# A change to a kernel

A Trainium2 kernel in Tile. Each change is traced through the code before it is run; then its result is given, and at the end why.

## The inputs

From the reference program:

~~~python
D_MODEL = 2048
BATCH = 1
SEQ = 128
DEPTH = 1
DEC_BATCH = 1
DEC_SEQ = 256
PAST_LEN = 128
GRID_W = 64
N_HEADS = D_MODEL // 256
HEAD_DIM = 128
ATT_W = N_HEADS * HEAD_DIM
MAX_KH = 8
KW = 16
QB = 16
KSPAN = QB + KW
N_QBLK = GRID_W // QB
Q_BLOCK = 128
FNET_GROUPS = 4
FNET_GDIM = D_MODEL // 16
FNET_W = FNET_GROUPS * FNET_GDIM
HY_W = D_MODEL // 4
HYENA_ORDER = 2
FILTER_EMB = 33
FILTER_FF = 64
MIN_DECAY = math.log(1e-2) / 1.5
MAX_DECAY = math.log(1e-2) / 0.3
W_MIX = ATT_W + FNET_W + HY_W
OFF_Q = 0
OFF_K = OFF_Q + ATT_W
OFF_V = OFF_K + ATT_W
OFF_GA = OFF_V + ATT_W
OFF_UB = OFF_GA + ATT_W
OFF_GB = OFF_UB + FNET_W
OFF_HC = OFF_GB + FNET_W
OFF_GC = OFF_HC + 3 * HY_W
OFF_MG = OFF_GC + HY_W
N_IN = OFF_MG + 3 * D_MODEL
EPS = 1e-6
NEG = -1e30
kernel_name = 'hybrid_natten_fnet_hyena_dit_step'
_drawn_inputs = setup_inputs
def setup_inputs(seed: int = 0) -> dict:
    key = jax.random.key(seed)
    ks = jax.random.split(key, 24)
    nrm = jax.random.normal
    f32 = jnp.float32
    return {
        'x_prompt': nrm(ks[0], (BATCH, SEQ, D_MODEL), f32),
        'x_sample': nrm(ks[1], (DEC_BATCH, DEC_SEQ, D_MODEL), f32),
        'cache_k': nrm(ks[2], (DEC_BATCH, DEPTH, PAST_LEN, N_HEADS, HEAD_DIM), f32),
        'cache_v': nrm(ks[3], (DEC_BATCH, DEPTH, PAST_LEN, N_HEADS, HEAD_DIM), f32),
        'c': nrm(ks[4], (DEC_BATCH, D_MODEL), f32),
        'c_ctx': nrm(ks[5], (D_MODEL,), f32),
        'norm_g': 1.0 + 0.01 * nrm(ks[6], (DEPTH, D_MODEL), f32),
        'w_ada': nrm(ks[7], (DEPTH, D_MODEL, 3 * D_MODEL), f32) * D_MODEL ** -0.5,
        'b_ada': 0.02 * nrm(ks[8], (DEPTH, 3 * D_MODEL), f32),
        'w_in': nrm(ks[9], (DEPTH, D_MODEL, N_IN), f32) * D_MODEL ** -0.5,
        'q_norm_g': 1.0 + 0.01 * nrm(ks[10], (DEPTH, HEAD_DIM), f32),
        'k_norm_g': 1.0 + 0.01 * nrm(ks[11], (DEPTH, HEAD_DIM), f32),
        'rpb': 0.1 * nrm(ks[12], (DEPTH, N_HEADS, 2 * MAX_KH - 1, 2 * KW - 1), f32),
        'conv_w': nrm(ks[13], (DEPTH, 3, 3 * HY_W), f32) * 3 ** -0.5,
        'conv_b': 0.02 * nrm(ks[14], (DEPTH, 3 * HY_W), f32),
        'f_w1': nrm(ks[15], (DEPTH, FILTER_EMB, FILTER_FF), f32) * FILTER_EMB ** -0.5,
        'f_b1': 0.1 * nrm(ks[16], (DEPTH, FILTER_FF), f32),
        'f_freq': 1.0 + 0.01 * nrm(ks[17], (DEPTH, FILTER_FF), f32),
        'f_w2': nrm(ks[18], (DEPTH, FILTER_FF, FILTER_FF), f32) * FILTER_FF ** -0.5,
        'f_b2': 0.1 * nrm(ks[19], (DEPTH, FILTER_FF), f32),
        'f_w3': nrm(ks[20], (DEPTH, FILTER_FF, HYENA_ORDER * 2 * HY_W), f32) * FILTER_FF ** -0.5,
        'hy_bias': 0.5 * nrm(ks[21], (DEPTH, HYENA_ORDER, HY_W), f32),
        'w_br': nrm(ks[22], (DEPTH, W_MIX, D_MODEL), f32) * ATT_W ** -0.5,
        'w_out': nrm(ks[23], (DEPTH, D_MODEL, D_MODEL), f32) * D_MODEL ** -0.5,
    }
def setup_inputs(seed=0):
    import zlib
    import numpy as np
    out = dict(_drawn_inputs(seed))
    spreads = {}
    factors = {'cache_k': 19.197,
     'norm_g': 6.245,
     'b_ada': 2.699,
     'q_norm_g': 64.0,
     'k_norm_g': 27.076,
     'rpb': 52.583,
     'conv_b': 8.0,
     'f_freq': 8.0,
     'cache_v': 8.0}
    for name, (base, spread) in spreads.items():
        noise = np.random.default_rng([zlib.crc32(name.encode()), seed]).standard_normal(out[name].shape)
        drawn = base * np.exp(spread * noise) if base else spread * noise
        out[name] = __import__('jax').numpy.asarray(drawn.astype(out[name].dtype))
    for name, factor in factors.items():
        out[name] = (out[name] * factor).astype(out[name].dtype)
    return out
~~~

## The kernel

This version passes the check below. Parts that the changes do not touch are left out, as marked.

~~~python
import math
from contextlib import ExitStack
import numpy as np
import concourse.bass as bass
import concourse.tile as tile
from concourse import mybir
from concourse._compat import with_exitstack
F32 = mybir.dt.float32
F32R = mybir.dt.float32r
I32 = mybir.dt.int32
AF = mybir.ActivationFunctionType
ALU = mybir.AluOpType
AX = mybir.AxisListType
PSUM = bass.MemoryType.PSUM
P = 128
D = 2048
CTX = 128
LAT = 256
TOK = CTX + LAT
NT = TOK // P
KT = D // P
GW = 64
HEADS = 8
DH = 128
HH = HEADS // 2
ATT = HEADS * DH
FW = 512
HW = 512
KWIN = 16
RPB_H = 15 * 31
EPS = 1e-6
QSCALE = DH ** -0.5
OFF_K = ATT
OFF_V = 2 * ATT
OFF_GA = 3 * ATT
OFF_UB = 4 * ATT
OFF_GB = OFF_UB + FW
OFF_HC = OFF_GB + FW
OFF_GC = OFF_HC + 3 * HW
OFF_MG = OFF_GC + HW
MAGIC = 12582912.0
TWO_PI_1 = 6.28125
TWO_PI_2 = 2.0 * math.pi - TWO_PI_1
LATENT, CONTEXT = 0, 1
Y_READY = ("ya0", "ya1", "yb", "yc")
LSL = slice(CTX, TOK)
CSL = slice(0, CTX)
# ... lines 48 to 94 left out
ADA = ((0, 256, -KT, 0), (256, 256, 0.1, 0.5), (512, 512, 4, 0.6), (1024, 512, 13, 1), (1536, 512, 27, 1))
BRANCHES = ((2, (6, 7)), (1, (4, 5)), (0, (0, 1, 2, 3)))
GROUPS = ((0, (0,)), (1, (1,)), (2, (2, 3)), (3, (4, 5)), (4, (6, 7)))
UB_EARLY, UB_LATE = (0, 1), (2, 3, 4, 5, 6, 7)
BLOB = (("fwde", 256), ("fwdo", 256), ("inve", 256), ("invo", 256), ("fnetl", 516), ("fnetc", 130), ("chan", 256))
N_FWD = 512
# ... lines 101 to 113 left out
class Weave:
    DMA_LATENCY = 2.2
    def __init__(self):
        self.t = 0.0
        self.dma = 12.5
        self.flows = []
        self.events = {}
        self.steps = 0
    def load(self, took):
        self.dma = max(self.dma, self.t) + took
        return self.dma + self.DMA_LATENCY
    def spawn(self, prio, gen):
        f = [prio, gen, self.t, None]
        self.flows.append(f)
        self.advance(f)
    def signal(self, name):
        self.events[name] = self.t
    def advance(self, f):
        try:
            f[3] = next(f[1])
        except StopIteration:
            self.flows.remove(f)
    def start(self, f):
        q = f[3]
        if q["pace"] > self.steps:
            return None
        at = max(f[2] + q["lat"], q["at"])
        for e in q["after"]:
            if e not in self.events:
                return None
            at = max(at, self.events[e] + q["wait"])
        return at
# ... lines 146 to 160 left out
def step(pe, lat=0.0, after=(), wait=0.0, pace=0, count=0, at=0.0):
    return dict(pe=pe, lat=lat, after=after, wait=wait, pace=pace, count=count, at=at)
MM4 = 0.86
MM3 = 0.65
MM2 = 0.44
TR = 0.11
LOAD = 1.42
X_AT = (5.5, 7.2, 8.9, 10.7, 12.4, 14.1)
PAIR = 4.15
@with_exitstack
def hybrid_block(ctx: ExitStack, tc: tile.TileContext, a: dict):
    nc = tc.nc
    const = ctx.enter_context(tc.tile_pool(name="const", bufs=1))
    big = ctx.enter_context(tc.tile_pool(name="big", bufs=1))
    stage = ctx.enter_context(tc.tile_pool(name="stage", bufs=1))
    work = ctx.enter_context(tc.tile_pool(name="work", bufs=1))
    W = Weave()
    ps_acc = ctx.enter_context(tc.tile_pool(name="ps_acc", bufs=5, space=PSUM))
    ps_aux = ctx.enter_context(tc.tile_pool(name="ps_aux", bufs=3, space=PSUM))
    N_BIG, N_W, N_HI, N_LO, N_AHEAD = 21, 4, 2, 2, 3
    phases = []
    def open_pool(name):
        phases.append(tc.tile_pool(name=name, bufs=1))
        return phases[-1].__enter__()
    def close_pool():
        phases.pop().__exit__(None, None, None)
# ... lines 187 to 189 left out
    N_ADA = 4
    def s6(shape, dt, name):
        return big.tile(shape, dt, tag="s6", name=name, bufs=N_BIG)
    def tmp(name, shape=None, dt=F32):
        return work.tile(shape or [P, 512], dt, tag="tmp", name=name, bufs=6)
    def acc():
        return ps_acc.tile([P, 512], F32, tag="acc", name="acc")
    def aux():
        return ps_aux.tile([P, 512], F32, tag="aux", name="aux")
    def mm(out, lhsT, rhs, start=True, stop=True):
        nc.tensor.matmul(out, lhsT, rhs, start=start, stop=stop)
    def mm3(out, lh, ll, rh, rl, start, stop):
        mm(out, lh, rh, start, False)
        mm(out, lh, rl, False, False)
        mm(out, ll, rh, False, stop)
    w_in = a["w_in"][0]
# ... lines 206 to 209 left out
    first = const.tile([P, 139 + P], F32, name="first")
# ... lines 211 to 216 left out
    blob = hyc.tile([P, nmat], F32, name="blob")
    fw3 = [s6([P, 1024], F32, "fw3") for _ in range(2)]
    win = s6([P, NT, HW], F32, "win")
    def filter_constants(*which):
        for n in which:
            W.load((1, 1, 1.5, 0.5)[n] * LOAD)
            if n < 2:
                nc.sync.dma_start(out=fw3[n], in_=a["f_w3"][:, 1024 * n:1024 * n + 1024])
            elif n == 2:
                nc.sync.dma_start(out=win, in_=a["win"])
            else:
                nc.sync.dma_start(out=blob[:, 0:N_FWD], in_=a["blob"][:, 0:N_FWD])
    mats = {}
    c0 = 0
# ... lines 231 to 233 left out
    def mat(n, q):
        return mats[n].rearrange("p (q c) -> p q c", q=q)
    fwde, fwdo, inve, invo = mat("fwde", 2), mat("fwdo", 2), mat("inve", 2), mat("invo", 2)
    fnetl, fnetc, chan = mat("fnetl", 2), mat("fnetc", 1), mat("chan", 2)
    ident_r = const.tile([P, P], F32R, name="ident_r")
    nc.scalar.copy(out=ident_r, in_=ident)
    def keep_warm():
        mm(aux()[:, 0:P], ident, ident)
    def bcast_row(out, row, hi, lo):
        pick = ident_r[:, row:row + 1].broadcast_to([P, P])
        mm(out, pick, hi, True, False)
        mm(out, pick, lo, False, True)
    def split(t, hi, lo):
        nc.scalar.copy(out=hi, in_=t)
        nc.vector.tensor_tensor(out=lo, in0=t, in1=hi.bitcast(F32), op=ALU.subtract)
        return hi, lo
    mask = const.tile([P, GW], F32, name="mask")
    qg = const.tile([P, DH], F32, name="qg")
    kg = const.tile([P, DH], F32, name="kg")
    def late_constants():
        W.load(1.5 * LOAD)
        nc.sync.dma_start(out=blob[:, N_FWD:nmat], in_=a["blob"][:, N_FWD:nmat])
        nc.sync.dma_start(out=mask, in_=a["mask"])
        nc.sync.dma_start(out=qg, in_=a["q_norm_g"][0].partition_broadcast(P))
        nc.sync.dma_start(out=kg, in_=a["k_norm_g"][0].partition_broadcast(P))
    vec2 = vec[:, P:139]
    cond = const.tile([P, KT, 32], F32, name="cond")
    nc.gpsimd.memset(cond, 0.0)
    nc.scalar.activation(cond[:, :, 0], vec[:, 0:16], AF.Silu)
    nc.scalar.activation(cond[:, :, 1], vec[:, 16:32], AF.Silu)
    ng = vec[:, 32:48]
    bsh = vec[:, 48:64]
    bsc = const.tile([P, KT], F32, name="bsc")
    nc.vector.tensor_scalar(out=bsc, in0=vec[:, 64:80], scalar1=1.0, scalar2=None, op0=ALU.add)
    ones = const.tile([P, 32], F32, name="ones")
    nc.gpsimd.memset(ones, 1.0)
    def rsqrt(out, ss, n, scale):
        v, t, y0 = [work.tile([P, 12], dt, tag="rs", name="rs", bufs=6)[:, 0:n] for dt in (F32, F32, I32)]
        nc.vector.tensor_scalar(out=v, in0=ss, scalar1=scale, scalar2=EPS, op0=ALU.mult, op1=ALU.add)
        yield step(0.0, lat=0.2)
        nc.vector.tensor_scalar(out=y0, in0=v.bitcast(I32), scalar1=1, scalar2=None, op0=ALU.arith_shift_right)
        yield step(0.0, lat=0.2)
        nc.vector.tensor_scalar(out=y0, in0=y0, scalar1=-1.0, scalar2=float(0x5F3759DF), op0=ALU.mult, op1=ALU.add)
        y = y0.bitcast(F32)
        for _ in range(3):
# ... lines 279 to 282 left out
            yield step(0.0, lat=0.2)
            nc.vector.scalar_tensor_tensor(out=out, in0=t, scalar=1.5, in1=y, op0=ALU.add, op1=ALU.mult)
            y = out
    xsrc = [a["x_prompt"][0], a["x_sample"][0, 0:P, :], a["x_sample"][0, P:2 * P, :]]
    xT = [s6([P, 4, TOK], F32, f"xT{g}") for g in range(4)]
    xtags = [("w", N_W), ("hi", N_HI), ("lo", N_LO)]
    xps = {}
    def x_loads():
        for t in range(NT):
            for q in range(2):
                tag, nb = xtags[t]
                xps[t, q] = stage.tile([P, 1024], F32, tag=tag, name=f"x{t}{q}", bufs=nb)
                nc.sync.dma_start(out=xps[t, q], in_=xsrc[t][:, 1024 * q:1024 * q + 1024])
    fwd_hi, fwd_lo = [adap.tile([P, 4, P], F32R, name=f"fwd_{n}") for n in ("hi", "lo")]
    rstd_b = adap.tile([P, TOK], F32, name="rstd_b")
    def x_norm():
        ss = work.tile([P, 2, NT], F32, tag="ss", name="x_ss", bufs=1)
        junk = s6([P, 1024], F32, "xjunk")
        arrival = iter(X_AT)
        for t in range(NT):
            for q in range(2):
# ... lines 304 to 306 left out
                for g2 in range(2):
                    pt = acc()
                    for k in range(4):
                        c0 = 512 * g2 + P * k
                        nc.tensor.transpose(out=pt[:, P * k:P * k + P], in_=xt[:, c0:c0 + P], identity=ident)
                    (nc.scalar.copy, nc.vector.tensor_copy)[g2](out=xT[2 * q + g2][:, :, P * t:P * t + P],
                                                                in_=pt.rearrange("p (k c) -> p k c", k=4))
        s1 = work.tile([P, NT], F32, tag="ss1", name="x_s1", bufs=1)
        r1 = work.tile([P, NT], F32, tag="ss2", name="x_r1", bufs=1)
        yield step(0.0, lat=2.3)
        nc.vector.tensor_tensor(out=s1, in0=ss[:, 0], in1=ss[:, 1], op=ALU.add)
        yield step(0.0, lat=0.2)
        yield from rsqrt(r1, s1, NT, 1.0 / D)
        yield step(0.7, lat=0.3, after=("ada0",))
        pt = acc()
        for t in range(NT):
            mm(pt[:, P * t:P * t + P], r1[:, t:t + 1].broadcast_to([P, P]), ident)
        nc.scalar.copy(out=rstd_b, in_=pt[:, 0:TOK])
        W.signal("x")
    am = const.tile([P, 2, KT], F32, name="am")
    sm = const.tile([P, 2, KT], F32, name="sm")
    h = hh, hl = [None] * 4, [None] * 4
    ada_loads = []
    def ada_load():
        b, kt = next(ada_order, (None, None))
        if b is None:
            return
        _, c0, wd, *_ = (b, *ADA[b])
        nk = 512 // wd
        if b == 0 and kt // nk >= N_ADA:
            w = s6([P, nk, 2, wd], F32, "w_ada")
        else:
            w = adap.tile([P, nk, 2, wd], F32, tag="ada", name="w_ada", bufs=N_ADA)
        rows = w_ada[P * kt:P * kt + P * nk, 0:2 * D].rearrange("(k p) (t c) -> p k t c", p=P, t=2)
        for k in range(nk):
            nc.sync.dma_start(out=w[:, k], in_=rows[:, k, :, c0:c0 + wd])
        ada_loads.append((w, W.load(LOAD)))
    ada_order = iter([(b, kt) for b, (c0, wd, *_) in enumerate(ADA) for kt in range(0, KT, 512 // wd)])
    def ada(b, c0, wd, pace, rate):
        nk, nh, hw = 512 // wd, wd // 256, wd // 2
        pa = None
        n = 1 if b == 0 else 2
        if b == 0:
            for i in range(KT // nk):
# ... lines 351 to 373 left out
        if b == 0:
            ahead.append(weights(w_in, 0, OFF_HC))
            next(ahead[0])
        yield step(nh * TR, lat=0.6, after=("x",), wait=1.0)
        with tc.high_priority():
# ... lines 379 to 383 left out
            v = pt[:, 0:hw].rearrange("p (h t r q) -> p t q r h", h=nh, t=2, r=2)
            k0 = c0 // P
            ksl = slice(k0, k0 + wd // P)
            def rh(x):
                return x.rearrange("p (r h) -> p r h", r=2)
            for m, t, bias in ((am, 1, bsc), (sm, 0, bsh)):
                for s in range(2):
                    nc.vector.tensor_tensor(out=rh(m[:, s, ksl]), in0=v[:, t, s], in1=rh(bias[:, ksl]), op=ALU.add)
            for s in range(2):
                nc.vector.tensor_tensor(out=am[:, s, ksl], in0=am[:, s, ksl], in1=ng[:, ksl], op=ALU.mult)
            g = k0 // 4
            if k0 % 4 == 0:
                hh[g] = s6([P, 4, TOK], F32R, f"h{g}_hi")
                hl[g] = s6([P, 4, TOK], F32R, f"h{g}_lo")
            parts = [(xT[g][:, kt % 4, sl], hh[g][:, kt % 4, sl], hl[g][:, kt % 4, sl], rstd_b[:, sl],
                      am[:, s, kt:kt + 1], sm[:, s, kt:kt + 1])
                     for kt in range(k0, k0 + wd // P) for s, sl in ((LATENT, LSL), (CONTEXT, CSL))]
            for x, hi, lo, r, scale, shift in parts:
                nc.vector.scalar_tensor_tensor(out=x, in0=x, scalar=scale, in1=r, op0=ALU.mult, op1=ALU.mult)
                nc.scalar.activation(hi, x, AF.Identity, bias=shift)
            for x, hi, lo, r, scale, shift in parts:
                nc.vector.scalar_tensor_tensor(out=lo, in0=x, scalar=shift, in1=hi.bitcast(F32), op0=ALU.add,
                                               op1=ALU.subtract)
        if b == 0:
            ahead[0] = [next(ahead[0])]
        W.signal(f"h{b}")
    def split_big(t, name):
        return split(t, s6([P, 4, TOK], F32R, name + "_hi"), s6([P, 4, TOK], F32R, name + "_lo"))
    ahead = []
    def weight_order():
        for g, kps in GROUPS:
            for i in range(4):
                yield from ((w_in, kp, OFF_HC + 512 * i) for kp in kps)
            if g == 1:
                yield from ((w_in, kp, OFF_UB) for kp in UB_EARLY)
        every = range(KT // 2)
        yield from ((w_in, kp, OFF_UB) for kp in UB_LATE)
        for c0 in [OFF_GB] + [off + 512 * hf for hf in range(2) for off in (OFF_K, 0, OFF_V, OFF_GA)]:
            yield from ((w_in, kp, c0) for kp in every)
        for ob in range(4):
            for br, kps in BRANCHES:
                yield from ((w_in, kp, OFF_MG + D * br + 512 * ob) for kp in every)
                yield from ((w_br, kp, 512 * ob) for kp in kps)
        for ob in range(4):
            yield from ((w_out, kp, 512 * ob) for kp in every)
    order, loaded, taken = list(weight_order()), [], [0]
    def prefetch(n):
        while len(loaded) < min(n, len(order)):
            src, kp, c0 = order[len(loaded)]
            w = stage.tile([P, 2, 512], F32, tag="w", name="w", bufs=N_W)
            nc.sync.dma_start(out=w, in_=src[256 * kp:256 * kp + 256, c0:c0 + 512].rearrange("(k p) c -> p k c", p=P))
            loaded.append((w, W.load(LOAD)))
    def weights(src, kp, c0):
        i = taken[0]
        taken[0] += 1
        assert order[i] == (src, kp, c0)
        w = loaded[i][0]
        wh = stage.tile([P, 2, 512], F32R, tag="hi", name="wh", bufs=N_HI)
        wl = stage.tile([P, 2, 512], F32R, tag="lo", name="wl", bufs=N_LO)
        nc.scalar.copy(out=wh, in_=w)
        yield
        nc.vector.tensor_tensor(out=wl, in0=w, in1=wh.bitcast(F32), op=ALU.subtract)
        yield wh, wl
    def products(src, c0, kps, n, product, evac, done=lambda kp: (), final=False):
        ps = None
        for kp in kps:
            last = kp == kps[-1]
            rounds = (((0, 0), (1, 0), (0, 1)),) if last and final else (((0, 0), (1, 0)), ((0, 1),))
            for r, parts in enumerate(rounds):
                pe = 2 * len(parts) * PAIR / (6 * n)
                for j in range(n):
                    if (r, j) == (0, 0):
                        i = taken[0]
                        yield step(pe, at=loaded[i][1] + 2.3 if i else 0.0, count=2 * pe / PAIR, after=done(kp),
                                   wait=2.0)
                        with tc.high_priority():
                            prefetch(i + N_W)
                            *_, w = ahead.pop() if ahead else weights(src, kp, c0)
                        ps = ps or [acc() for _ in range(n)]
                    else:
                        yield step(pe, count=2 * pe / PAIR)
                    for k in range(2):
                        for px, pw in parts:
                            product(ps[j], j, 2 * kp + k, px, w[pw][:, k, :], kp == kps[0] and k == px == pw == 0,
                                    last and k == pw == 1)
                    if last and (r, j) >= (len(rounds) - 1, 0):
                        with tc.high_priority():
                            evac(j, ps[j])
    def chan_block(src, c0, kps, x, evac, done=lambda kp: ()):
        def product(ps, j, kt, px, w, start, stop):
            mm(ps[:, 0:TOK], w[:, P * j:P * j + P], x[px][kt // 4][:, kt % 4, :], start, stop)
        yield from products(src, c0, kps, 4, product, lambda j, ps: evac(j, ps[:, 0:TOK]), done)
    def tok_block(src, c0, x, evac, final=False, kps=range(KT // 2), done=lambda kp: ()):
        def product(ps, t, kt, px, w, start, stop):
            mm(ps, x[px][kt // 4][:, kt % 4, P * t:P * t + P], w, start, stop)
        yield from products(src, c0, kps, NT, product, evac, done, final=final)
    specE, specO, specC = [None] * 2, [None] * 2, [None] * 2
    specX = s6([P, 2, HW], F32, "specX")
    def sin_layer(ps, n, col, name):
        g = tmp(name + "_a")[0:n, 0:TOK]
        r = tmp(name + "_n")[0:n, 0:TOK]
        nc.vector.tensor_scalar(out=g, in0=ps[0:n, 0:TOK], scalar1=vec2[0:n, col:col + 1], scalar2=vec2[0:n, 9:10],
                                op0=ALU.add, op1=ALU.mult)
        nc.vector.tensor_scalar(out=r, in0=g, scalar1=1.0 / (2.0 * math.pi), scalar2=MAGIC, op0=ALU.mult, op1=ALU.add)
        nc.vector.tensor_scalar(out=r, in0=r, scalar1=MAGIC, scalar2=None, op0=ALU.subtract)
        for cst in (TWO_PI_1, TWO_PI_2):
            nc.vector.scalar_tensor_tensor(out=g, in0=r, scalar=-cst, in1=g, op0=ALU.mult, op1=ALU.add)
        nc.vector.tensor_scalar(out=g, in0=g, scalar1=3.1415925, scalar2=-3.1415925, op0=ALU.min, op1=ALU.max)
        yield step(0.0, lat=3.2)
        nc.scalar.activation(g, g, AF.Sin)
        return g
    def filters():
        yield step(0.7, at=3.3)
# ... lines 497 to 499 left out
        def split_w3(x):
            w = s6([P, 1024], F32R, "fw3hl")
            nc.scalar.copy(out=w, in_=x)
            nc.vector.tensor_tensor(out=w[64:P], in0=x[64:P], in1=w[64:P].bitcast(F32), op=ALU.subtract)
            return w
        yield step(0.7, lat=0.6)
# ... lines 506 to 508 left out
        f2s = split(f2, tmp("f2h", None, F32R)[:, 0:TOK], tmp("f2l", None, F32R)[:, 0:TOK])
        yield step(0.0, pace=0.1)
        filter_constants(2, 3)
        fw3s = [split_w3(x) for x in fw3]
        hw = [s6([P, NT, HW], F32, f"hw{j}") for j in range(4)]
        for jj, t in ((0, 0), (0, 1), (0, 2), (2, 0), (2, 1), (2, 2)):
            for j in (jj, jj + 1):
                yield step(MM2, lat=0.3, after=("h0",), wait=7.0)
                ph = aux()
                ts_, cs_ = slice(P * t, P * t + P), slice(512 * (j % 2), 512 * (j % 2) + 512)
                for i, f in enumerate(f2s):
                    mm(ph, f[:, ts_], fw3s[j // 2][:, cs_], i == 0, i == 1)
                nc.vector.tensor_tensor(out=hw[j][:, t, :], in0=ph, in1=win[:, t, :], op=ALU.mult)
        split(blob[:, 0:N_FWD].rearrange("p (q c) -> p q c", q=4), fwd_hi, fwd_lo)
        for s, ts in ((CONTEXT, (0,)), (LATENT, (1, 2))):
            pz = aux()
            for t in ts:
                yield step(0.0, lat=1.0)
                ab = [tmp("habs") for _ in range(4)]
                for j in range(4):
                    nc.scalar.activation(ab[j], hw[j][:, t, :], AF.Abs)
                yield step(1.0, lat=2.2, after=("h1" if s == CONTEXT else "h2",))
                for j in range(4):
                    mm(pz[32 * j:32 * j + 32, :], ones, ab[j], t == ts[0], t == ts[-1])
            r = tmp("hrec")
            nc.vector.tensor_scalar(out=r, in0=pz, scalar1=EPS, scalar2=None, op0=ALU.add)
            for c in range(4):
                nc.vector.reciprocal(out=r[:, P * c:P * c + P], in_=r[:, P * c:P * c + P])
            rh, rl = split(r, tmp("rh", None, F32R), tmp("rl", None, F32R))
            for j in range(4):
                yield step(MM2, lat=7.5 if j == 0 else 0.5)
                pb = aux()
                bcast_row(pb, 32 * j, rh, rl)
                for t in ts:
                    nc.vector.tensor_tensor(out=hw[j][:, t, :], in0=hw[j][:, t, :], in1=pb, op=ALU.mult)
        for o in range(2):
            fw, bw = hw[2 * o], hw[2 * o + 1]
            for t in range(2):
                nc.gpsimd.memset(bw[0:1, t, :], 0.0)
            E = specE[o] = s6([P, 3, HW], F32, f"specE{o}")
            O = specO[o] = s6([P, 3, HW], F32, f"specO{o}")
            C = specC[o] = s6([P, 3, HW], F32, f"specC{o}")
            for T, m, t in ((E, 0, 1), (O, 2, 2), (C, 0, 0)):
                x = s6([P, 3, HW], F32R, "evod")
                eh, el, oh, od = x[:, 0, :], x[:, 1, :], x[:, 2, :], fw[:, t, :]
                ev, ol = tmp("ev"), tmp("ol", None, F32R)
                nc.vector.tensor_tensor(out=ev, in0=od, in1=bw[:, t, :], op=ALU.add)
                nc.vector.tensor_tensor(out=od, in0=od, in1=bw[:, t, :], op=ALU.subtract)
                split(ev, eh, el)
                split(od, oh, ol)
                mh, ml = fwd_hi[:, m:m + 2], fwd_lo[:, m:m + 2]
                yield step(MM3, lat=10)
                pr = aux()
                mm3(pr, mh[:, 0, :], ml[:, 0, :], eh, el, True, True)
                nc.scalar.copy(out=T[:, 0, :], in_=pr)
                nc.vector.tensor_copy(out=T[:, 2, :], in_=T[:, 0, :])
                yield step(MM3, lat=0.2)
                pi = aux()
                mm3(pi, mh[:, 1, :], ml[:, 1, :], oh, ol, True, True)
                nc.scalar.copy(out=T[:, 1, :], in_=pi)
                if T is O:
                    nc.vector.tensor_copy(out=specX[:, o, :], in_=T[:, 0, :])
                    nc.scalar.copy(out=specX[0:1, o, :], in_=pi[0:1, :])
                    nc.scalar.activation(T[0:1, 2, :], pi[0:1, :], AF.Copy, scale=-1.0)
                else:
                    yield step(MM3, lat=0.2)
                    pn = aux()
                    mm3(pn[0:32, :], mh[:, 1, 0:32], ml[:, 1, 0:32], eh, el, True, True)
                    nc.scalar.copy(out=T[0:1, 2, :], in_=pn[0:1, :])
                nc.gpsimd.memset(T[0:1, 1, :], 0.0)
        W.signal("filters")
    hc = [None] * 4
    def hc_part(i, first_, block, kps):
        def evac(j, ps):
            if first_:
                if hc[i] is None:
                    hc[i] = s6([P, 4, TOK], F32, f"hc{i}")
                nc.scalar.copy(out=hc[i][:, j, :], in_=ps)
            else:
                nc.vector.tensor_tensor(out=hc[i][:, j, :], in0=ps, in1=hc[i][:, j, :], op=ALU.add)
        yield from chan_block(w_in, OFF_HC + 512 * i, kps, h, evac, lambda kp: (f"h{block}",))
    def short_conv(i):
        x = hc[i]
        o = s6([P, 4, TOK], F32, f"conv{i}")
        for j in range(4):
            ct = 4 * i + j
            def wc(tap):
                r = 80 + 12 * tap + ct
                return vec[:, r:r + 1]
            nc.scalar.activation(o[:, j, :], x[:, j, :], AF.Identity, bias=vec[:, 116 + ct:117 + ct], scale=wc(1))
            for lo, hi in ((0, CTX), (CTX, TOK)):
                for tap, so, si in ((0, slice(lo + 1, hi), slice(lo, hi - 1)),
                                    (2, slice(lo, hi - 1), slice(lo + 1, hi))):
                    nc.vector.scalar_tensor_tensor(out=o[:, j, so], in0=x[:, j, si], scalar=wc(tap), in1=o[:, j, so],
                                                   op0=ALU.mult, op1=ALU.add)
        return o
    def long_conv(pool, o, z, xg):
        zt = pool.tile([P, NT, HW], F32, name="zt")
        for t in range(NT):
            yield step(4 * TR, lat=8.0 if t == 0 else 0.6)
            pt = aux()
            for j in range(4):
                src = z[:, j, CSL] if t == 0 else z[:, j, LSL].rearrange("p (n two) -> p two n", two=2)[:, t - 1, :]
                nc.tensor.transpose(out=pt[:, P * j:P * j + P], in_=src, identity=ident)
            nc.scalar.copy(out=zt[:, t, :], in_=pt)
        E, O, C = specE[o], specO[o], specC[o]
        X = specX[:, o, :]
        yre = pool.tile([P, 3, HW], F32, name="yre")
        yim = pool.tile([P, 3, HW], F32, name="yim")
        started = set()
        def term(y, m, zf, k, sign=1):
            if (id(y), m) not in started:
                started.add((id(y), m))
                nc.vector.tensor_tensor(out=y[:, m, :], in0=zf, in1=k, op=ALU.mult)
                return
            t = tmp("cm")
            nc.vector.tensor_tensor(out=t, in0=zf, in1=k, op=ALU.mult)
            nc.vector.tensor_tensor(out=y[:, m, :], in0=y[:, m, :], in1=t, op=ALU.add if sign > 0 else ALU.subtract)
        gap = iter((3.2, 3.2, 4.2, 5.2, 5.2, 5.2))
        for t, m, re, im in (
# ... lines 629 to 642 left out
        for j in range(4):
            js = slice(P * j, P * j + P)
            yield step(1.35, lat=9.0 if j == 0 else 2.0)
            py = aux()
            for n, c, m in ((0, LSL.start, inve), (1, LSL.start + P, invo), (2, 0, inve)):
# ... lines 648 to 651 left out
            for zz, yy in ((z[:, j, CSL], py[:, CSL]), (zl, py[:, LSL].rearrange("p (two n) -> p two n", two=2))):
                nc.vector.scalar_tensor_tensor(out=zz, in0=zz, scalar=hb, in1=yy, op0=ALU.mult, op1=ALU.add)
            nc.vector.tensor_tensor(out=z[:, j, :], in0=z[:, j, :], in1=xg[:, j, :], op=ALU.mult)
    def fourier(u, gate):
        for g in range(4):
            gs = slice(P * g, P * g + P)
            yield step(1.1, lat=1.5, after=("u", "gb", "conv1"), wait=2.0)
            p1 = aux()
            for l in range(2):
# ... lines 661 to 663 left out
            v = pq[:, 0:388].rearrange("p (t c) -> p t c", t=2)
            nc.scalar.copy(out=v[:, :, 0:129], in_=p1[:, 0:258].rearrange("p (t c) -> p t c", t=2))
            nc.scalar.copy(out=v[:, :, 129:194], in_=p1[:, 258:388].rearrange("p (t c) -> p t c", t=2))
            yield step(0.7, lat=1.5)
            p2 = aux()
            mm(p2[:, 0:194], chan[:, 0, :], v[:, 0, :])
            mm(p2[:, 194:388], chan[:, 1, :], v[:, 1, :])
            qs = tmp("qs")
            nc.scalar.copy(out=qs[:, 0:194], in_=p2[:, 194:388])
            y = tmp("yb")[:, 0:TOK]
            for o, c0, n in ((CTX, 0, LAT), (0, 129, CTX)):
                h = n // 2
                nc.vector.tensor_tensor(out=y[:, o:o + h + 1], in0=p2[:, c0:c0 + h + 1], in1=qs[:, c0:c0 + h + 1],
                                        op=ALU.subtract)
                nc.vector.tensor_tensor(out=y[:, o + h + 1:o + n][:, ::-1], in0=p2[:, c0 + 1:c0 + h],
                                        in1=qs[:, c0 + 1:c0 + h], op=ALU.add)
            nc.vector.tensor_tensor(out=gate[:, g, :], in0=y, in1=gate[:, g, :], op=ALU.mult)
    def gated(name):
        t = s6([P, 4, TOK], F32, name)
        def evac(j, ps):
            nc.scalar.activation(t[:, j, :], ps, AF.Silu)
        return t, evac
    def copied(name):
        t = s6([P, NT, 512], F32, name)
        def evac(i, ps):
            nc.scalar.copy(out=t[:, i, :], in_=ps)
        return t, evac
    def qk_norm(x, g, name, out=None):
        ss = work.tile([P, 12], F32, tag="sk", name="sk", bufs=2)
        r = work.tile([P, 12], F32, tag="qkr", name="qk_r", bufs=2)
        for i in range(NT):
            yield step(0.0, lat=1.5)
            for h in range(HH):
                junk = work.tile([P, DH], F32, tag="junk", name="junk", bufs=2)
                nc.scalar.activation(junk, x[:, i, DH * h:DH * h + DH], AF.Square,
                                     accum_out=ss[:, HH * i + h:HH * i + h + 1])
        yield step(0.0, lat=1.5)
        yield from rsqrt(r, ss, 12, 1.0 / DH)
        for i in range(NT):
            yield step(0.0, lat=3.5 if i == 0 else 1.5)
            for h in range(HH):
                v = x[:, i, DH * h:DH * h + DH]
# ... lines 706 to 710 left out
    def flip(x):
        return x.rearrange("p (r c) -> p r c", r=LAT // GW)[:, :, ::-1]
    def heads_T(x, t, flipped=False):
        for h in range(HH):
            yield step(3 * TR, lat=0.6)
            pt = aux()
            for i in range(NT):
                nc.tensor.transpose(out=pt[:, P * i:P * i + P], in_=x[:, i, DH * h:DH * h + DH], identity=ident)
            if flipped:
                nc.scalar.copy(out=t[:, h, CSL], in_=pt[:, CSL])
                nc.scalar.copy(out=flip(t[:, h, LSL]), in_=pt[:, LSL].rearrange("p (r c) -> p r c", c=GW))
            else:
                nc.scalar.copy(out=t[:, h, :], in_=pt[:, 0:TOK])
    def att_tile(name):
        return att_pool[0].tile([P, 512], F32, tag="att", name=name, bufs=4)
    def softmax(st, n):
        nmx = work.tile([P, 1], F32, tag="nmx", name="nmx", bufs=3)
        sm_ = work.tile([P, 1], F32, tag="sme", name="sme", bufs=3)
        nc.vector.tensor_reduce(out=nmx, in_=st[:, 0:n], axis=AX.X, op=ALU.max, negate=True)
        nc.scalar.activation(st[:, 0:n], st[:, 0:n], AF.Exp, bias=nmx, accum_out=sm_)
        nc.vector.reciprocal(out=sm_, in_=sm_)
        nc.vector.tensor_scalar(out=st[:, 0:n], in0=st[:, 0:n], scalar1=sm_, scalar2=None, op0=ALU.mult)
    def attention(hf, q, k, v, ga):
        rpb = a["rpb"][0]
        ck, cv = att_tile("ck"), att_tile("cv")
        hs = slice(HH * hf, HH * hf + HH)
        nc.gpsimd.dma_start(out=ck, in_=a["cache_k"][0, 0, :, hs, :].rearrange("t h d -> t (h d)"))
        nc.gpsimd.dma_start(out=cv, in_=a["cache_v"][0, 0, :, hs, :].rearrange("t h d -> t (h d)"))
        def rpb_load(h):
            tiles = []
            for i in range(2):
                bm = att_pool[0].tile([P, TOK], F32, tag="bm", name="bm", bufs=4)
                for r in range(2):
                    off = rpb.offset + (HH * hf + h) * RPB_H + (7 - (2 * i + r)) * 31 + 15 - (GW - 1)
                    nc.sync.dma_start(out=bm[GW * r:GW * r + GW, 0:LAT].rearrange("p (r c) -> p r c", r=4),
                                      in_=bass.AP(rpb.tensor, off, [[1, GW], [31, 4], [1, GW]]))
                nc.gpsimd.memset(bm[:, LAT:TOK], 0.0)
                W.load(0.3 * LOAD)
                tiles.append(bm)
            return tiles
        bms = rpb_load(0)
        yield step(4 * TR, lat=5.0, after=(f"k{hf}", f"q{hf}"))
        pc = aux()
        for h in range(HH):
            nc.tensor.transpose(out=pc[:, P * h:P * h + P], in_=ck[:, DH * h:DH * h + DH], identity=ident)
        ckT = att_tile("ckT")
        nc.scalar.copy(out=ckT, in_=pc)
        kT = s6([P, HH, TOK], F32, f"kT{hf}")
        qT = s6([P, HH, TOK], F32, f"qT{hf}")
        yield from heads_T(k, kT)
        yield from heads_T(q, qT, True)
        for h in range(HH):
            vs = slice(DH * h, DH * h + DH)
            pT = att_pool[0].tile([P, 3, LAT], F32, tag="pT", name="pT", bufs=2)
            pcT = att_pool[0].tile([P, P], F32, tag="pcT", name="pcT", bufs=2)
            sts = []
            ahead_bms = rpb_load(h + 1) if h + 1 < HH else None
            for i in range(2):
                bm = bms[i]
                bw = bm[:, 0:LAT].rearrange("p (r c) -> p r c", r=4)
                nc.vector.tensor_tensor(out=bw, in0=bw, in1=mask.unsqueeze(1).broadcast_to([P, 4, GW]), op=ALU.add)
                yield step(0.66, lat=0.8 if i == 0 else 0.3)
                s = aux()
                qs = qT[:, h, CTX + P * i:CTX + P * i + P]
                mm(s[:, 0:LAT], qs, kT[:, h, LSL])
                mm(s[:, LAT:TOK], qs, ckT[:, vs])
                st = tmp("st")
                nc.vector.scalar_tensor_tensor(out=st[:, 0:TOK], in0=s[:, 0:TOK], scalar=QSCALE, in1=bm,
                                               op0=ALU.mult, op1=ALU.add)
                softmax(st, TOK)
                sts.append(st)
            bms = ahead_bms
            yield step(0.22, lat=0.3)
            s = aux()
            mm(s[:, 0:CTX], qT[:, h, CSL], kT[:, h, CSL])
            stc = tmp("st")
            nc.vector.tensor_scalar(out=stc[:, 0:CTX], in0=s[:, 0:CTX], scalar1=QSCALE, scalar2=None, op0=ALU.mult)
            softmax(stc, CTX)
            for i in range(2):
                yield step(3 * TR, lat=(14.0 if h == 0 else 7.0) if i == 0 else 1.0)
                tp = aux()
                for c in range(3):
                    nc.tensor.transpose(out=tp[:, P * c:P * c + P], in_=sts[i][:, P * c:P * c + P], identity=ident)
                nc.scalar.copy(out=pT[:, :, P * i:P * i + P], in_=tp[:, 0:TOK].rearrange("p (c q) -> p c q", c=3))
            yield step(TR, lat=1.0)
            tp = aux()
            nc.tensor.transpose(out=tp[:, 0:P], in_=stc[:, 0:P], identity=ident)
            nc.scalar.copy(out=pcT, in_=tp[:, 0:P])
            yield step(1.6, lat=1.5)
            po = aux()
            for c, vv in enumerate((v[:, 1, vs], v[:, 2, vs], cv[:, vs])):
                mm(po[:, LSL], vv, pT[:, c, :], c == 0, c == 2)
            mm(po[:, CSL], v[:, 0, vs], pcT)
            gl = ga[:, h, LSL].rearrange("p (r c) -> p r c", c=GW)
            nc.vector.tensor_tensor(out=gl, in0=flip(po[:, LSL]), in1=gl, op=ALU.mult)
            nc.vector.tensor_tensor(out=ga[:, h, CSL], in0=po[:, CSL], in1=ga[:, h, CSL], op=ALU.mult)
    y = y_hi, y_lo = [None] * 4, [None] * 4
    def ada_flow():
        for b, (c0, wd, pace, rate) in enumerate(ADA):
            yield from ada(b, c0, wd, pace, rate)
            if b == 2:
                late_constants()
        close_pool()
        W.signal("ada")
    def hyena():
        yield step(0.0, after=("hc", "filters", "ada"), wait=1.0)
        hyt = open_pool("hyena")
        z, x1, x2 = [short_conv(i) for i in range(3)]
        gc = hc[3]
        for j in range(4):
            nc.scalar.activation(gc[:, j, :], gc[:, j, :], AF.Silu)
        yield step(0.0, lat=3.0)
        yield from long_conv(hyt, 0, z, x1)
        W.signal("conv0")
        yield from long_conv(hyt, 1, z, x2)
        W.signal("conv1")
        close_pool()
        nc.vector.tensor_tensor(out=z, in0=z, in1=gc, op=ALU.mult)
        y_hi[3], y_lo[3] = split_big(z, "yc")
        W.signal("yc")
    def fnet(u, gb):
        yield from fourier(u, gb)
        y_hi[2], y_lo[2] = split_big(gb, "yb")
        W.signal("yb")
    gates = []
    def ada_gate():
        yield step(0.0, after=("ya1",), wait=12.0)
# ... lines 838 to 840 left out
        bias = pool.tile([P, 512], F32, name="gate_bias")
        nc.gpsimd.memset(bias, 0.0)
        ones_r = pool.tile([P, P], F32R, name="ones_r")
        nc.scalar.activation(ones_r, ident, AF.Copy, bias=1.0, scale=0.0)
        for s in range(2):
            gates.append(pool.tile([P, 4, 512], F32, name=f"gate{s}"))
        def load(i):
            w = pool.tile([P, 512], F32, tag="w_gate", name="w_gate", bufs=4)
            kt, c = i % KT, 2 * D + 512 * (i // KT)
            nc.sync.dma_start(out=w, in_=w_ada[P * kt:P * kt + P, c:c + 512])
            return w
        ws = [load(i) for i in range(N_AHEAD)]
        for j in range(4):
            nc.gpsimd.dma_start(out=bias[0:1, :], in_=b_ada[0:1, 2 * D + 512 * j:2 * D + 512 * j + 512])
            part = [pool.tile([P, 512], F32, tag=f"part{s}", name=f"gate_part{s}", bufs=1) for s in range(2)]
            for kt in range(KT):
                i = KT * j + kt
                yield step(0.0, pace=base + 2.7 * i)
                ws.append(load(i + N_AHEAD) if i + N_AHEAD < 4 * KT else None)
                w = ws.pop(0)
                for s in range(2):
                    before = bias if kt == 0 else part[s]
                    nc.vector.scalar_tensor_tensor(out=part[s], in0=w, scalar=cond[:, kt, s:s + 1], in1=before,
                                                   op0=ALU.mult, op1=ALU.add)
            hl_ = [split(part[s], tmp("gate_hi", None, F32R), tmp("gate_lo", None, F32R)) for s in range(2)]
            for s in range(2):
                yield step(MM2, lat=7.0 if s == 0 else 0.3)
                pg = aux()
                mm(pg, ones_r, hl_[s][0], True, False)
                mm(pg, ones_r, hl_[s][1], False, True)
                nc.scalar.copy(out=gates[s][:, j, :], in_=pg)
        W.signal("gate")
    def att_flow(hf, q, k, v, ga):
        if hf == 0:
            yield step(0.0, after=("yc", "yb"))
            close_pool()
            att_pool.append(open_pool("att"))
        yield from attention(hf, q, k, v, ga)
        y_hi[hf], y_lo[hf] = split_big(ga, f"ya{hf}")
        W.signal(f"ya{hf}")
    def qkv(hf):
        c = 512 * hf
        if hf == 0:
            yield step(0.0, after=("conv0",))
        k, ek = copied(f"k{hf}")
        yield from tok_block(w_in, OFF_K + c, h, ek)
        hs = slice(HH * hf, HH * hf + HH)
        W.spawn(1, qk_norm(k, kg, f"k{hf}", a["new_k"][0, 0, :, hs, :]))
        q, eq = copied(f"q{hf}")
        yield from tok_block(w_in, c, h, eq)
        W.spawn(1, qk_norm(q, qg, f"q{hf}"))
        v, ev = copied(f"v{hf}")
        yield from tok_block(w_in, OFF_V + c, h, ev)
        nc.gpsimd.dma_start(out=a["new_v"][0, 0, :, hs, :].rearrange("t h d -> t (h d)"), in_=v[:, 0, :])
        ga, eg = gated(f"gateA{hf}")
        yield from chan_block(w_in, OFF_GA + c, range(8), h, eg)
        W.spawn(1, att_flow(hf, q, k, v, ga))
    def main():
        for g, (block, kps) in enumerate(GROUPS):
            for i in range(4):
                yield from hc_part(i, g == 0, block, kps)
            if g == 1:
                u, ev = copied("u")
                yield from tok_block(w_in, OFF_UB, h, ev, kps=UB_EARLY)
        W.signal("hc")
        def ev_add(t, ps):
            nc.vector.tensor_tensor(out=u[:, t, :], in0=ps, in1=u[:, t, :], op=ALU.add)
        yield from tok_block(w_in, OFF_UB, h, ev_add, kps=UB_LATE)
        W.signal("u")
        gb, ev = gated("gateB")
        yield from chan_block(w_in, OFF_GB, range(8), h, ev)
        W.signal("gb")
        W.spawn(2, fnet(u, gb))
        for hf in range(2):
            yield from qkv(hf)
        merged, m = [None] * 4, ([None] * 4, [None] * 4)
        def merged_T(obs, lat):
            for ob in obs:
                m[0][ob], m[1][ob] = [s6([P, 4, TOK], F32R, f"m{ob}_{n}") for n in ("hi", "lo")]
                for c in range(4):
                    yield step(NT * TR, lat=lat)
                    lat = 0.4
                    pt = aux()
                    for t in range(NT):
                        nc.tensor.transpose(out=pt[:, P * t:P * t + P], in_=merged[ob][:, t, P * c:P * c + P],
                                            identity=ident)
                    split(pt[:, 0:TOK], m[0][ob][:, c, :], m[1][ob][:, c, :])
            W.signal(f"m{obs[-1]}")
        for ob in range(4):
            m32 = merged[ob] = s6([P, NT, 512], F32, f"merged{ob}")
            for bi, (br, kps) in enumerate(BRANCHES):
                g = s6([P, NT, 512], F32, "mgate")
                def ev_gate(t, ps):
                    nc.scalar.activation(g[:, t, :], ps, AF.Sigmoid)
                yield from tok_block(w_in, OFF_MG + D * br + 512 * ob, h, ev_gate)
                if ob == 3 and bi == 2:
                    W.spawn(1, merged_T((0, 1, 2), 2.0))
                def ev_br(t, ps):
                    if bi == 0:
                        nc.vector.tensor_tensor(out=m32[:, t, :], in0=ps, in1=g[:, t, :], op=ALU.mult)
                    else:
                        x = tmp("mt")
                        nc.vector.tensor_tensor(out=x, in0=ps, in1=g[:, t, :], op=ALU.mult)
                        nc.vector.tensor_tensor(out=m32[:, t, :], in0=m32[:, t, :], in1=x, op=ALU.add)
                yield from tok_block(w_br, 512 * ob, y, ev_br, kps=kps, done=lambda kp: (Y_READY[kp // 2],))
        W.spawn(1, merged_T((3,), 4.0))
        osrc = [a["y_prompt"][0], a["y_sample"][0, 0:P, :], a["y_sample"][0, P:2 * P, :]]
        for ob in range(4):
            cs = slice(512 * ob, 512 * ob + 512)
            def ev_out(t, ps):
                xr = s6([P, 512], F32, "xr")
                nc.gpsimd.dma_start(out=xr, in_=xsrc[t][:, cs])
                o = tmp("o")
                nc.vector.tensor_tensor(out=o, in0=ps, in1=gates[CONTEXT if t == 0 else LATENT][:, ob, :], op=ALU.mult)
                last = ob == 3
                nc.vector.tensor_tensor(out=o, in0=o, in1=xr, op=ALU.add)
                (nc.sync if last else nc.gpsimd).dma_start(out=osrc[t][:, cs], in_=o)
            def done(kp):
                return ("m2", "gate") if kp < 6 else ("m3",)
            yield from tok_block(w_out, 512 * ob, m, ev_out, final=(ob == 3), done=done)
    x_loads()
    E = mybir.EngineType
# ... lines 963 to 973 left out
_INS = ["x_prompt", "x_sample", "cache_k", "cache_v", "c", "c_ctx", "norm_g", "w_ada", "b_ada", "w_in",
        "q_norm_g", "k_norm_g", "rpb", "conv_w", "conv_b", "f_w1", "f_b1", "f_freq", "f_w2", "f_b2",
        "f_w3", "hy_bias", "w_br", "w_out"]
_OUTS = {"y_prompt": (1, CTX, D), "y_sample": (1, LAT, D),
         "new_k": (1, 1, CTX, HEADS, DH), "new_v": (1, 1, CTX, HEADS, DH)}
def kernel(**inputs):
# ... lines 980 to 986 left out
    for n, v in arrays.items():
        aps[n[3:]] = nc.dram_tensor(n, v.shape, mybir.dt.from_np(v.dtype), kind="ExternalInput").ap()
    for n, shape in _OUTS.items():
        aps[n] = nc.dram_tensor(f"out_{n}", shape, F32, kind="ExternalOutput").ap()
# ... lines 991 to 995 left out
~~~

## The check

Each version is built for the chip and then run in the instruction-level simulator with its race detector on. The run must end, and the outputs must be finite and agree with the reference within bounds. A version can fail by a data race, a semaphore race, a deadlock, NaN or inf, wrong values, a read of memory that it has not written, or a refusal by the build. The simulator fills memory that was never written with NaN and refuses most reads of bytes that still belong to an earlier tile. Tile gives a tile its slot at its first write; tiles of one tag take their slots in the order in which the code first writes them, while other ready work may be reordered; a deadlock over slots is found when the kernel is built.

## Change 1, to the kernel above

~~~diff
--- before.py
+++ after.py
@@ -415,10 +415,10 @@
             for i in range(4):
                 yield from ((w_in, kp, OFF_HC + 512 * i) for kp in kps)
             if g == 1:
-                yield from ((w_in, kp, OFF_UB) for kp in UB_EARLY)
+                yield from ((w_in, kp, c0) for c0 in (OFF_UB, OFF_GB) for kp in UB_EARLY)
         every = range(KT // 2)
-        yield from ((w_in, kp, OFF_UB) for kp in UB_LATE)
-        for c0 in [OFF_GB] + [off + 512 * hf for hf in range(2) for off in (OFF_K, 0, OFF_V, OFF_GA)]:
+        yield from ((w_in, kp, c0) for c0 in (OFF_UB, OFF_GB) for kp in UB_LATE)
+        for c0 in [off + 512 * hf for hf in range(2) for off in (OFF_K, 0, OFF_V, OFF_GA)]:
             yield from ((w_in, kp, c0) for kp in every)
         for ob in range(4):
             for br, kps in BRANCHES:
@@ -902,13 +902,19 @@
             if g == 1:
                 u, ev = copied("u")
                 yield from tok_block(w_in, OFF_UB, h, ev, kps=UB_EARLY)
+                gb = s6([P, 4, TOK], F32, "gateB")
+                def ev_first(j, ps):
+                    nc.scalar.copy(out=gb[:, j, :], in_=ps)
+                yield from chan_block(w_in, OFF_GB, UB_EARLY, h, ev_first)
         W.signal("hc")
         def ev_add(t, ps):
             nc.vector.tensor_tensor(out=u[:, t, :], in0=ps, in1=u[:, t, :], op=ALU.add)
         yield from tok_block(w_in, OFF_UB, h, ev_add, kps=UB_LATE)
         W.signal("u")
-        gb, ev = gated("gateB")
-        yield from chan_block(w_in, OFF_GB, range(8), h, ev)
+        def ev_gb(j, ps):
+            nc.vector.tensor_tensor(out=gb[:, j, :], in0=ps, in1=gb[:, j, :], op=ALU.add)
+            nc.scalar.activation(gb[:, j, :], gb[:, j, :], AF.Silu)
+        yield from chan_block(w_in, OFF_GB, UB_LATE, h, ev_gb)
         W.signal("gb")
         W.spawn(2, fnet(u, gb))
         for hf in range(2):
~~~

### Trace

1. The diff, hunk by hunk.
 - `weight_order`, group 1: after the four `OFF_HC` columns it now yields `OFF_UB` for kp 0, 1 and then `OFF_GB` for kp 0, 1. This touches the order of the `w`/`hi`/`lo` tiles.
 - `weight_order`, after the groups: `OFF_UB` then `OFF_GB` for kp 2..7. `OFF_GB` leaves the later list.
 - `main`, g == 1: `gb = s6([P, 4, TOK], F32, "gateB")`, `ev_first`, and a `chan_block` over `UB_EARLY`. This touches tag `s6` (pool `big`, 21 slots) and four `acc` tiles.
 - `main`, after "u": `gated("gateB")` is replaced by `ev_gb`, an add from PSUM followed by an in-place Silu, over `UB_LATE`.

2. Do the takes match `assert order[i] == (src, kp, c0)`? Group 0 yields HC columns 0..3 with kp 0, positions 0..3. Group 1 yields HC with kp 1, positions 4..7. Then come UB kp 0, 1 at 8, 9 and GB kp 0, 1 at 10, 11. `main` calls `tok_block(w_in, OFF_UB, ...)` and then `chan_block(w_in, OFF_GB, UB_EARLY, ...)` at g == 1, the same order. Groups 2, 3 and 4 take 4·2 each, positions 12..35. UB kp 2..7 is 36..41 and GB kp 2..7 is 42..47, as in `main`. K starts at 48, the total it had before. The assertion holds.

3. Are the rows of h available for the early GB? kp 0, 1 give kt 0..3, so `x[px][kt // 4]` is `hh[0]`/`hl[0]`. These are written by `ada` blocks 0 (kt 0, 1) and 1 (kt 2, 3). Group 1 has already waited on `h1` through `lambda kp: (f"h{block}",)`. The write is in the program before the read.

4. Is the split sum right? Early part: start is true at kp == 0 with k == px == pw == 0, and stop at kp == 1. For j = 0..3, `ev_first` copies `ps[:, 0:TOK]` to `gb[:, j, :]`. Late part: start at kp == 2 in a new `acc` tile, and `ev_gb` at kp == 7 adds the old value before Silu. All eight kp enter once and Silu is applied once. `W.signal("gb")` still follows. The values close.

5. Operand legality: `ev_gb` has one PSUM input and one SBUF input on VectorE. The Trainium skill's PSUM page allows at most one tensor input from PSUM. The output equals the SBUF input element for element. The Silu on ScalarE reads what VectorE wrote to the same tile, an edge Tile tracks. `acc` has 5 buffers and each chan block uses 4, each evacuated at its last round. Nothing fails here.

6. What does the earlier first write of `gb` do to the 21 `s6` slots? Each slot is 4·384·4 = 6144 bytes, also 3·512·4. Previously `gb` was first written by `gated`'s evac, at kp 7 of GB, after `W.signal("hc")` and all of UB. Now `ev_first` writes it in group 1, before `W.signal("hc")`. `hyena` begins with `step(0.0, after=("hc", "filters", "ada"), wait=1.0)`, and `Weave.start` returns None until those events exist. So on every weave order `gb` is first written before `conv0`.

7. The tiles held when `short_conv(0)` first writes `o = s6(..., "conv0")`:
 - h: `hh[0..3]`, `hl[0..3]`, 8. They are read by K, Q, V and the `OFF_MG` blocks much later.
 - hc0..hc3: 4. hc0 is being read by the convolution itself; hc3 is `gc`, read after the second long convolution.
 - specE, specO, specC for o = 0, 1: 6, bound in `long_conv` by `E, O, C = specE[o], specO[o], specC[o]`.
 - specX: 1, bound by `X = specX[:, o, :]`.
 - u: 1, written at g == 1 and read by `fourier`.
 - gb: 1, now.
 The total is 21. `conv0` needs a 22nd slot. Part of `long_conv` is left out, so the exact reads of E, O, C and X are not printed. The names are bound there for use.

8. Could one of the 21 be freed first? hc0's release needs `nc.scalar.activation(o[:, j, :], x[:, j, :], ...)`, which writes the `conv0` tile that has no slot. hc1 and hc2 have the same use behind conv1 and conv2, whose first writes follow conv0's in the tag. The spec tiles are released after `long_conv`, which transposes `z`, i.e. conv0. The h tiles wait for blocks whose outputs k0, q0 and so on are `s6` tiles first written later than conv0 (`qkv(0)` waits for "conv0").

9. Could `fourier` be reordered ahead and release u and gb? Its step carries `after=("u", "gb", "conv1")`, so its code comes after both long convolutions. Its `p1 = aux()` is of tag `aux`, with 3 slots given in code order. The earlier `aux` tiles include `pt` of `long_conv`, written from `z`, which waits for conv0. So `fourier` cannot pass. The chain is a cycle: conv0 waits for a slot, and every holder waits for conv0.

10. Check of the count against the version before. Without `gb`, 20 are held; conv0 takes the 21st, frees hc0, conv1 takes that, and so on. After the three convs 20 are held again, so the base's later `gb` still finds a slot. So 21 is exactly sufficient with a late `gb` and one too few with an early one. If the base's `gb` had also preceded conv0 it would have hit the same count; its evac comes behind eight further kp of GB and six of UB after "hc".

11. An earlier pressure point in `filters`: at C of o = 1 the tiles are hw2, hw3, `evod`, specX, six spec tiles, hc 4 and u, 15. With h at six tiles and xT3 still held, 7, that is 22 less none: 15 + 7 = 22. Resolving the sum: hw2, hw3 (2) + `evod` (1) + specX (1) + 6 + 4 + 1 = 15, so u or a later h tile must come after this point in the passing order, or the six spec tiles include one not yet needed. The order there depends on `Weave` times and on left-out lines, so this point decides nothing. With `gb` added it can only be tighter, and its failure would be the same slot wait.

12. Weighing. Order, sums, operands and PSUM tiles close. The fault is the slot count: `gb` is alive across `short_conv`, where the 21 slots are already taken by h, hc, spec, u and gb itself. It holds on every order of flows, because "hc" is signalled after `ev_first`. Tile's slot assignment would meet the cycle while the kernel is built, before any value is computed. The forecast is a deadlock over `s6` slots.

Verdict before the run: it deadlocks (chance of passing: 6 in 100).

### Result

The version deadlocked.

~~~text
DeadlockException: Deadlock detected!
Tile conv0_2529 (needed by I-2530, InstActivation from kernel.py::598) is waiting for a slot of tag 's6' of pool 'big' (bufs=21); all of that tag's slots are held by gateB_1264, h0_hi_395, h0_lo_396, h1_hi_1058, h1_lo_1059, h2_hi_1480, h2_lo_1481, h3_hi_1951, h3_lo_1952, hc0_477, hc1_528, hc2_679, hc3_787, specC0_1251, specC1_1662, specE0_1249, specE1_1660, specO0_1250, specO1_1661, specX_109, u_1125.
Tile wh_2731 (needed by I-2733, InstTensorCopy from kernel.py::443) is waiting for a slot of tag 'hi' of pool 'stage' (bufs=2); all of that tag's slots are held by wh_2657, wh_2701.
Tile w_2770 (needed by I-2771, InstDMACopy from kernel.py::434) is waiting for a slot of tag 'w' (without tag= or offset=, a tile's tag is its name) of pool 'stage' (bufs=4); all of that tag's slots are held by w_2631, w_2655, w_2699, w_2729.
If the tiles on a line above must be live at the same time, raise bufs= for their tag or give some of them another tag.
  line 997, in kernel: with tile.TileContext(nc) as tc:
~~~

## Trying a fix

Steps 6 to 8 found this fault. The 21 holders of `s6` that the message lists are step 7's: eight h tiles, hc0 to hc3, seven spec tiles, `u_1125` and `gateB_1264`; `conv0_2529` finds none free. A repair must let the convolutions run without a further slot.

~~~diff
--- before.py
+++ after.py
@@ -588,7 +588,8 @@
                 nc.vector.tensor_tensor(out=hc[i][:, j, :], in0=ps, in1=hc[i][:, j, :], op=ALU.add)
         yield from chan_block(w_in, OFF_HC + 512 * i, kps, h, evac, lambda kp: (f"h{block}",))
-    def short_conv(i):
-        x = hc[i]
-        o = s6([P, 4, TOK], F32, f"conv{i}")
+    def short_conv(pool, i):
+        x = pool.tile([P, 4, TOK], F32, name=("zt", "yre", "yim")[i])
+        o = hc[i]
+        nc.vector.tensor_copy(out=x, in_=o)
         for j in range(4):
             ct = 4 * i + j
@@ -816,5 +817,5 @@
         yield step(0.0, after=("hc", "filters", "ada"), wait=1.0)
         hyt = open_pool("hyena")
-        z, x1, x2 = [short_conv(i) for i in range(3)]
+        z, x1, x2 = [short_conv(hyt, i) for i in range(3)]
         gc = hc[3]
         for j in range(4):
~~~

Each `hc` tile is copied into a tile of `hyt` under the tag that `long_conv` uses later, and the result goes back into `hc[i]`. Both shapes take 6144 bytes, so no pool grows. The `s6` holders stay at 21; `x1` and the first spec tiles are freed before `k0` needs one. The risk is a later slot order or a left-out use of `hyt`, which seems small. Chance of passing: 88 in 100.

The patched version passed the check.

The run confirms that 21 slots suffice once the convolutions need none; it was not made on a chip. The patch cures the fault and keeps the change. It costs three copies, and `zt`, `yre` and `yim` now wait for the convolutions' reads. "Each `hc` tile is copied" is false: `range(3)` leaves `hc3` out. "A repair must" is too strong, as a later `gb` would also free a slot.

## Why change 1 failed

The rule that decides the case is that a tile gets its slot at its first write, and tiles of one tag are first written in code order; it is stated in the check, and the count comes from the message and the code. Before the change `gb` was first written by `gated`'s evac, late in the GB block, so the convolutions found a slot left. The waits on `w` and `hi` tiles are likely consequences.

On a chip. The build stops while the instructions are being ordered, so no program exists and nothing reaches a chip.

The trace in hindsight. The cause is right, decided by steps 6 to 8. Step 11 is false: "15 + 7 = 22". Before `evod` for C of o = 1 is first written, the in-place subtract has finished with `bw`, so `hw3` can be released, and `specC1` is not yet written. That leaves `hw2`, `evod`, `specX`, five spec tiles, four `hc` and `u`, 13; with 7 it is 20, or 21 with `gateB`. Of the ways out that the step names, the last, that the six spec tiles "include one not yet needed", is true: it is `specC1`. In the failing version the message numbers `u_1125` and `h2_hi_1480` before `specE1_1660`, so they did not come later. The message also shows that this point was passed, since `specC1_1662` holds a slot, and the patched version passes it with the early `gb` in place. Step 7's spec reads rested partly on left-out lines of `long_conv`; the holder list shows that those tiles were still held.

To carry over. When a change moves a long-lived tile's first write ahead of other tiles of its tag, count the holders at each later first write, and check whether any holder can be released without the tile that waits.
